# A change to a kernel

A Trainium2 kernel in Tile. Each change is traced through the code before it is run; then its result is given, and at the end why.

## The inputs

From the reference program:

~~~python
D_MODEL = 1024
BATCH = 1
SEQ = 1024
DEPTH = 1
GRID_W = 64
N_HEADS_A = 8
HEAD_DIM = 64
W_ATTN = N_HEADS_A * HEAD_DIM
WIN_H = 8
WIN_W = 16
N_BLOCKS_B = 8
BLOCK_W = 64
W_LRU = N_BLOCKS_B * BLOCK_W
CONV_W = 4
C_LRU = 8.0
SPLITS = (W_ATTN, W_ATTN, W_ATTN, W_ATTN, W_LRU, W_LRU, D_MODEL, D_MODEL)
D_IN = sum(SPLITS)
ALPHA = (2 * DEPTH) ** 0.25
BETA = (8 * DEPTH) ** -0.25
LN_EPS = 1e-5
kernel_name = "hybrid_natten_rglru_deepnorm_encoder"
_drawn_inputs = setup_inputs
def setup_inputs(seed: int = 0) -> dict:
    key = jax.random.key(seed)
    ks = jax.random.split(key, 16)
    f32 = jnp.float32
    D = D_MODEL
    x = jax.random.normal(ks[0], (BATCH, SEQ, D), f32)
    emb_ln_g = 1.0 + 0.01 * jax.random.normal(ks[1], (D,), f32)
    emb_ln_b = 0.01 * jax.random.normal(ks[2], (D,), f32)
    w_in = jax.random.normal(ks[3], (DEPTH, D, D_IN), f32) * D ** -0.5
    rpb = 0.1 * jax.random.normal(ks[4], (DEPTH, N_HEADS_A, 2 * WIN_H - 1, 2 * WIN_W - 1), f32)
    conv_w = jax.random.normal(ks[5], (DEPTH, CONV_W, W_LRU), f32) * CONV_W ** -0.5
    conv_b = 0.01 * jax.random.normal(ks[6], (DEPTH, W_LRU), f32)
    lru_gate_w = jax.random.normal(ks[7], (DEPTH, 2, 2, N_BLOCKS_B, BLOCK_W, BLOCK_W), f32) * BLOCK_W ** -0.5
    lru_gate_b = 0.01 * jax.random.normal(ks[8], (DEPTH, 2, 2, N_BLOCKS_B, BLOCK_W), f32)
    a_c = jax.random.uniform(ks[9], (DEPTH, 2, W_LRU), f32, 0.9, 0.999)
    a_base = a_c ** (1.0 / C_LRU)
    lru_lambda = jnp.log(a_base) - jnp.log1p(-a_base)
    w_branch_attn = jax.random.normal(ks[10], (DEPTH, W_ATTN, D), f32) * (W_ATTN ** -0.5) * BETA
    w_branch_lru = jax.random.normal(ks[11], (DEPTH, W_LRU, D), f32) * (W_LRU ** -0.5) * BETA
    b_merge = 0.01 * jax.random.normal(ks[12], (DEPTH, 2, D), f32)
    w_out = jax.random.normal(ks[13], (DEPTH, D, D), f32) * (D ** -0.5) * BETA
    ln_g = 1.0 + 0.01 * jax.random.normal(ks[14], (DEPTH, D), f32)
    ln_b = 0.01 * jax.random.normal(ks[15], (DEPTH, D), f32)
    return {"x": x, "emb_ln_g": emb_ln_g, "emb_ln_b": emb_ln_b, "w_in": w_in, "rpb": rpb,
            "conv_w": conv_w, "conv_b": conv_b, "lru_gate_w": lru_gate_w, "lru_gate_b": lru_gate_b,
            "lru_lambda": lru_lambda, "w_branch_attn": w_branch_attn, "w_branch_lru": w_branch_lru,
            "b_merge": b_merge, "w_out": w_out, "ln_g": ln_g, "ln_b": ln_b}
def setup_inputs(seed=0):
    import zlib
    import numpy as np
    out = dict(_drawn_inputs(seed))
    spreads = {}
    factors = {'emb_ln_g': 5.257,
     'emb_ln_b': 4.091,
     'rpb': 8.0,
     'conv_b': 5.943,
     'lru_gate_b': 64.0,
     'w_branch_attn': 3.997,
     'b_merge': 35.963,
     'ln_g': 33.115,
     'ln_b': 32.956}
    for name, (base, spread) in spreads.items():
        noise = np.random.default_rng([zlib.crc32(name.encode()), seed]).standard_normal(out[name].shape)
        drawn = base * np.exp(spread * noise) if base else spread * noise
        out[name] = __import__('jax').numpy.asarray(drawn.astype(out[name].dtype))
    for name, factor in factors.items():
        out[name] = (out[name] * factor).astype(out[name].dtype)
    return out
~~~

## The kernel

This version passes the check below. Parts that the changes do not touch are left out, as marked.

~~~python
import itertools
import math
from contextlib import ExitStack
import concourse.bass as bass
import concourse.tile as tile
from concourse import mybir
from concourse._compat import with_exitstack
from concourse.masks import make_identity
F32 = mybir.dt.float32
F32R = mybir.dt.float32r
AF = mybir.ActivationFunctionType
ALU = mybir.AluOpType
P = 128
S = 1024
D = 1024
NK = D // P
H = 8
DH = 64
GR, GC = 16, 64
NT = S // P
HALF = 512
ALPHA = 2.0 ** 0.25
EPS = 1e-5
TWICE = 4.0
C_LRU = 8.0
N_PAIR = 17
WARM = 18, 4, 6
CONV_AT = (14, 31, 52, 73)
GATE_AT = (21, 31, 42, 52, 63, 73, 84, 94)
LATE_AT = (109, 109, 110, 111, 112)
HEAD_AT = 116
LO_POOL = ("a11", "a22")
HI_POOL = ("a12", "s2", "s1", "s3", "s4")
U_PAIRS = (1, 6)
BLOCKS = (1, 0, 6, 2, 3, 4, 5, 7)
SCORES = (0, 1, 2, 5, 6, 7, 3, 4)
PV_LAG = 3
FILL = (16, 20, 20, 20, 20, 20, 20, 20, 12)
BIAS_W = 7 * P
SM_CW, SM_CB, SM_GB, SM_LAM, SM_BM, SM_N = 0, 16, 20, 36, 44, 60
HALVES = ((slice(0, 64), slice(64, P)), (slice(64, P), slice(0, 64)))
TILES = [(slice(0, GR), slice(8 * i, 8 * i + 8)) for i in range(NT)]
def near(t):
    return range(max(t - 1, 0), min(t + 2, NT))
def tiled(ap, n):
    return ap[:, n * HALF:(n + 1) * HALF].rearrange("p (j r c) -> p j r c", r=GR, c=8)
def gridded(ap, n):
    return ap.rearrange("p (r j c) -> p j r c", r=GR, c=8)[:, 4 * n:4 * n + 4]
@with_exitstack
def encoder_kernel(ctx, tc, x, gb1, gb, w_qk, w_v, w_s, w_ba, w_bb, w_gate, smalls, bias, w_out, out):
    nc = tc.nc
    V, A, G, PE, SP = nc.vector, nc.scalar, nc.gpsimd, nc.tensor, nc.sync
    def pool(name, side="left", **kw):
        return tc.alloc_tile_pool(name=name, bufs=1, side=side, reuse_waits="tile", **kw)
    ps0 = tc.alloc_tile_pool(name="ps0", bufs=4, space=bass.MemoryType.PSUM, reuse_waits="tile")
    psg = tc.alloc_tile_pool(name="psg", bufs=1, space=bass.MemoryType.PSUM, reuse_waits="tile")
    banks = [ps0]
    dram = tc.alloc_tile_pool(name="dram", bufs=1, space=bass.MemoryType.DRAM)
    cst = pool("cst")
    hb = pool("hb")
    wsp = pool("wsp")
    hts = [pool(f"ht{c}") for c in (4, 3, 1, 2)]
    hb12 = pool("hb12", "right")
    turns = []
    places = itertools.chain((0, 1, 2, 3, 0, 1, 2, 0, 2, 3, 1), itertools.cycle((2, 3, 0, 1)))
    def bank(name):
        if turns:
            return banks[0].tile([P, HALF], F32, tag=next(turns[0]), bufs=2, name=name)
        if banks[0] is ps0:
            return ps0.tile([P, HALF], F32, tag=f"b{next(places)}", bufs=1, name=name)
        return banks[0].tile([P, HALF], F32, tag="bank", name=name)
    h_d = dram.tile([NT, P, D], F32, name="h_d")
    v_d = dram.tile([4, P, NT, 4 * DH], F32, name="v_d")
    q_d = dram.tile([H // 2, P, 2, S], F32, name="q_d")
    k_d = dram.tile([H // 2, P, 2, S], F32, name="k_d")
    rs_d = dram.tile([H, NT, P], F32, name="rs_d")
    za_d = dram.tile([4, P, S], F32, name="za_d")
    zb_d = dram.tile([4, P, S], F32, name="zb_d")
    yb_d = dram.tile([4, P, S], F32, name="yb_d")
    ga_d = dram.tile([NK, P, S], F32, name="ga_d")
    gb_d = dram.tile([NK, P, S], F32, name="gb_d")
    ident = cst.tile([P, P], F32, name="ident")
    make_identity(nc, ident[:])
    eps_t = cst.tile([P, 1], F32, name="eps_t")
    V.memset(eps_t[:], EPS)
    eps_z = cst.tile([P, 1], F32, name="eps_z")
    V.memset(eps_z[:], EPS * TWICE * TWICE)
    smh = cst.tile([P, SM_N], F32, name="smh")
    warm = cst.tile([P, 1], F32, name="warm")
    A.activation(warm[:], eps_t[:], AF.Sqrt)
    sm = cst.tile([P, SM_N], F32, name="sm")
    def pair(pl, shape, name, **kw):
        return [pl.tile(shape, F32R, name=f"{name}_{c}", **({**kw, "tag": kw["tag"] + c} if "tag" in kw else kw))
                for c in "hl"]
    B11 = pair(hb, [P, 4, HALF], "b11")
    B21 = pair(hb, [P, 4, HALF], "b21")
    B22 = pair(hb, [P, 4, HALF], "b22")
    B12 = pair(hb12, [P, 4, HALF], "b12")
    blocks = [[B11, B12], [B21, B22]]
    def lo_of(eng, lo, full, hi):
        eng.tensor_tensor(lo, full, hi.bitcast(F32), ALU.subtract)
    def mm3(o, ops, quantum=None, first=True, last=True):
        prods = [p for (lh, ll), (rh, rl) in ops for p in ((lh, rh), (ll, rh), (lh, rl))]
        for i, (a, b) in enumerate(prods):
            PE.matmul(o, a, b, start=first and i == 0, stop=last and i == len(prods) - 1,
                      skip_group_check=not (first and last))
            if quantum and i % quantum == quantum - 1:
                yield
    def run(gen):
        for _ in gen:
            pass
    OPS = ("a11", "a12", "s2", "s1", "s3", "s4", "a22")
    INTO = dict(s2="a11", s3="a11", a22="a11", s4="s1")
    wpl = pool("wpl", "right")
    ln = pool("ln", "right")
    order = tc.manual_schedule(engines={V.engine, A.engine, G.engine, SP.engine})
    order.__enter__()
    v_tags = [f"w{o}{c}" for o in OPS for c in "hl"] + ["a11", "a22"]
    wv = [[wsp.tile([P, HALF], F32R, tag=t, bufs=2 if t == "a22" else 1, name=f"wv{c}{k}")
           for k, t in enumerate(v_tags[8 * c:8 * c + 8])] for c in range(2)]
    gb_t = [[wsp.tile([P, HALF], F32, tag=f"s{2 * z + c + 1}", name=f"gb{z}{c}") for c in range(2)] for z in range(2)]
    wvs = [hts[0].tile([P, 4, HALF], F32, tag="ht4" + c, name=f"wvs{c}") for c in "hl"]
    gb_row = hts[2].tile([16, P], F32, tag="ht1h", name="gb_row")
    gb_col = hts[2].tile([P, 16], F32, tag="ht1l", name="gb_col")
    zero = wsp.tile([P, P], mybir.dt.bfloat16, tag="a21", name="zero")
    V.memset(zero[:], 0.0)
    clock = bank("clock")
    qk_s, qk_w = {}, {}
    def qk_load(m):
        qk_s[m] = wpl.tile([P, NK, P], F32, tag="ws", bufs=1, name=f"wqk{m}_s")
        SP.dma_start(qk_s[m][:], w_qk[m])
    def qk_hi(m):
        qk_w[m] = pair(wpl, [P, NK, P], f"wqk{m}", tag="w", bufs=2)
        A.copy(qk_w[m][0][:], qk_s[m][:])
    def qk_lo(m):
        hi, lo = qk_w[m]
        lo_of(G, lo[:], qk_s.pop(m)[:], hi[:])
    def qk_prep(m):
        qk_hi(m)
        qk_lo(m)
    xs, sts = {}, {}
    def load_x(i):
        xs[i] = ln.tile([P, D], F32, tag="x", bufs=5, name=f"x{i}")
        if i == 0:
            for sl in halves:
                SP.dma_start(xs[i][:, sl], x[i][:, sl])
        else:
            SP.dma_start(xs[i][:], x[i])
    def load_wv(c):
        SP.dma_start(wvs[c // 2][:, 2 * (c % 2):2 * (c % 2) + 2, :], w_v[:, 2 * c:2 * c + 2, :])
    def wv_hi(k):
        A.copy(wv[0][k][:], wvs[k // 4][:, k % 4, :])
    def wv_lo(k):
        lo_of(G, wv[1][k][:], wvs[k // 4][:, k % 4, :], wv[0][k][:])
    def warm_up(n):
        for _ in range(n):
            PE.matmul(clock[:, :P], zero[:], zero[:], start=True, stop=True)
    gps = [[psg.tile([P, HALF], F32, name=f"gps{z}{c}") for c in range(2)] for z in range(2)]
    halves = [slice(c * HALF, (c + 1) * HALF) for c in range(2)]
    def gb_spread(z, c):
        for k in range(4):
            r = 8 * z + 4 * c + k
            PE.transpose(gps[z][c][:, k * P:(k + 1) * P], gb_col[:, r:r + 1].to_broadcast([P, P]), ident[:])
    def gb_copy(z, c):
        A.copy(gb_t[z][c][:], gps[z][c][:])
    def ln_stats(i):
        st, mv, e = (ln.tile([P, n], F32, tag=f"ln{n}{c}", bufs=2, name=f"ln{i}{c}")
                     for n, c in ((12, "t"), (2, "m"), (4, "e")))
        sts[i] = st, mv, e[:, 3:4], e[:, 0:3]
        sd, ve = sts[i][2:]
        for c in range(2):
            V.bn_stats(st[:, 6 * c:6 * c + 6], xs[i][:, halves[c]])
        V.bn_aggr(mv[:], st[:].rearrange("p (c s) -> p c s", c=2))
        V.tensor_scalar(ve[:, 0:1], mv[:, 1:2], EPS, -0.5, ALU.add, ALU.mult)
    def ln_root(i):
        st, mv, sd, ve = sts[i]
        A.activation(sd, mv[:, 1:2], AF.Sqrt, bias=eps_t[:])
    def ln_sums(i):
        ln_stats(i)
        ln_root(i)
    def ln_rstd(i):
        st, mv, sd, ve = sts[i]
        V.reciprocal(sd, sd)
        V.tensor_scalar(ve[:, 1:2], sd, sd, ve[:, 0:1], ALU.mult, ALU.mult)
        V.tensor_scalar(sd, ve[:, 1:2], 1.5, sd, ALU.add, ALU.mult)
    def ln_v(i, c):
        z, (st, mv, sd, ve), sl = xs[i], sts[i], halves[c]
        V.scalar_tensor_tensor(z[:, sl], z[:, sl], mv[:, 0:1], gps[0][c][:], ALU.subtract, ALU.mult)
        if c == 0:
            ln_rstd(i)
        V.scalar_tensor_tensor(z[:, sl], z[:, sl], sd, gps[1][c][:], ALU.mult, ALU.add)
    def ln_scale(i):
        z, (st, mv, sd, ve) = xs[i], sts[i]
        ln_rstd(i)
        V.tensor_scalar(ve[:, 2:3], mv[:, 0:1], -1.0, sd, ALU.mult, ALU.mult)
        A.activation(z[:], z[:], AF.Identity, bias=ve[:, 2:3], scale=sd)
    def ln_g(i):
        z = xs[i]
        for c in range(2):
            for w, op in enumerate((ALU.mult, ALU.add)):
                G.tensor_tensor(z[:, halves[c]], z[:, halves[c]], gb_t[w][c][:], op)
    def keep(i):
        SP.dma_start(h_d[i], xs[i][:])
    tps = {}
    def turn(i, kk):
        tp = tps[i, kk] = bank(f"tp{i}_{kk}")
        for k4 in range(4):
            k = 4 * kk + k4
            PE.transpose(tp[:, k4 * P:(k4 + 1) * P], xs[i][:, k * P:(k + 1) * P], ident[:])
    def ti(i):
        return slice((i % 4) * P, (i % 4 + 1) * P)
    def tp4(i, kk):
        return tps[i, kk][:].rearrange("p (k t) -> p k t", k=4)
    def turn_hi(i, kk):
        A.copy(blocks[kk][i // 4][0][:, :, ti(i)], tp4(i, kk))
    def turn_lo(i, kk):
        hi, lo = blocks[kk][i // 4]
        lo_of(V, lo[:, :, ti(i)], tp4(i, kk), hi[:, :, ti(i)])
    Ts = {}
    tt = {}
    def f(t, i):
        return t[:, :, ti(i)].bitcast(F32)
    def t_full(i):
        tag = ("a22", "a21", "a12", "a22")[i - 4]
        tt[i, 3] = wsp.tile([P, 4, P], F32, tag=tag, bufs=2 if tag == "a22" else 1, name=f"t3_{i}")[:]
        t12 = ln.tile([P, 2, 4, P], F32, tag="x", bufs=5, name=f"t12_{i}")
        tt[i, 1], tt[i, 2] = t12[:, 0], t12[:, 1]
        t1, t2, t3 = (tt[i, c] for c in (1, 2, 3))
        A.copy(t3, tp4(i, 0))
        V.tensor_tensor(t1, tp4(i, 0), f(B11[0], i), ALU.subtract)
        V.tensor_tensor(t1, t1, f(B11[1], i), ALU.subtract)
        V.tensor_tensor(t2, tp4(i, 1), t1, ALU.subtract)
        V.tensor_tensor(t3, tp4(i, 1), t3, ALU.subtract)
    def t_last(i):
        t4 = tt[i, 4] = tt[i, 2]
        V.tensor_tensor(t4, f(B21[0], i), t4, ALU.subtract)
        V.tensor_tensor(t4, t4, f(B21[1], i), ALU.add)
    def t_hi(i, *cs):
        for c in cs:
            A.copy(Ts[c][0][:, :, ti(i)], tt[i, c])
    def t_lo(i, *cs):
        for c in cs:
            lo_of(G, Ts[c][1][:, :, ti(i)], tt[i, c], Ts[c][0][:, :, ti(i)])
    vos, vn = {}, {}
    def v_part(i, kind, ks):
        if i not in vos:
            vos[i], vn[i] = bank(f"v{i}"), 0
        for k in ks:
            a = blocks[k // 4][i // 4][kind == "a"][:, k % 4, ti(i)]
            PE.matmul(vos[i][:], a, wv[kind == "w"][k][:], start=vn[i] == 0, stop=vn[i] == 23)
            vn[i] += 1
    outs = {}
    def v_hi(i):
        vs = outs["v", i] = ln.tile([P, H, 2, DH], F32R, tag="vs", bufs=2, name=f"vs{i}")
        A.copy(vs[:, :, 0, :], vos[i][:].rearrange("p (h d) -> p h d", d=DH))
    def v_lo(i):
        vs = outs["v", i]
        lo_of(V, vs[:, :, 1, :], vos.pop(i)[:].rearrange("p (h d) -> p h d", d=DH), vs[:, :, 0, :])
    def v_store(i):
        SP.dma_start(v_d[:, :, i, :].rearrange("h p c -> p h c"),
                     outs.pop(("v", i))[:].rearrange("p (h e) z d -> p h (e z d)", e=2).bitcast(F32))
    qos = {}
    def q_part(m, n, cols=slice(0, HALF)):
        if (m, n) not in qos:
            qos[m, n] = bank(f"q{m}_{n}")
        run(mm3(qos[m, n][:, cols], [([t[:, 4 * kk + k, :] for t in qk_w[m]], [t[:, k, cols] for t in blocks[kk][n]])
                                     for kk in range(2) for k in range(4)]))
    def q_hi(m, n):
        qs = outs["q", m, n] = ln.tile([P, 2, HALF], F32R, tag="vs", bufs=2, name=f"q{m}{n}")
        A.activation(qs[:, 0, :], qos[m, n][:], AF.Copy, scale=0.125)
    def q_lo(m, n):
        qs = outs["q", m, n]
        V.scalar_tensor_tensor(qs[:, 1, :], qos.pop((m, n))[:], 0.125, qs[:, 0, :].bitcast(F32), ALU.mult, ALU.subtract)
    def q_store(m, n):
        qs = outs.pop(("q", m, n))
        SP.dma_start(q_d[m][:, :, halves[n]], qs[:].bitcast(F32))
    s_a, s_w = {}, {}
    def s_load(p, *names):
        for z, o in enumerate(names if p < N_PAIR else ()):
            if p:
                t = wsp.tile([P, 4, P], F32, tag=o, bufs=2 if o == "a22" else 1, name=f"{o}_{p}f")[:]
            else:
                if z == 0:
                    place = dict(pool=ln, tag="x", bufs=5) if o == "a21" else dict(pool=wpl, tag="ws", bufs=1)
                    both = place.pop("pool").tile([P, 2, 4, P], F32, name=f"{o}_{p}f", **place)
                t = both[:, z]
            SP.dma_start(t, w_s[p, ("a11", "a21", "a12", "a22").index(o)])
            s_a[p, o] = t
    def s_sum(p, *names):
        for o in names if p < N_PAIR else ():
            a, b, op = dict(s1=("a21", "a22", ALU.add), s2=("s1", "a11", ALU.subtract),
                            s3=("a11", "a21", ALU.subtract), s4=("a12", "s2", ALU.subtract))[o]
            t = s_a[p, o] = wsp.tile([P, 4, P], F32, tag=o, name=f"{o}_{p}f")[:]
            V.tensor_tensor(t, s_a[p, a], s_a[p, b], op)
    def s_hi(p, o):
        if p < N_PAIR:
            s_w[p, o] = pair(wsp, [P, 4, P], f"w{o}_{p}", tag="w" + o)
            (G.tensor_copy if p and o in HI_POOL else A.copy)(s_w[p, o][0][:], s_a[p, o])
    def s_lo(p, o):
        if p < N_PAIR:
            hi, lo = s_w[p, o]
            lo_of(G if p and o in LO_POOL else V, lo[:], s_a[p, o], hi[:])
    K0, K1, KS, BOTH = range(4), range(4, 8), range(8), range(2)
    A.dma_start(gb_row[:], gb1.rearrange("o z (r f) -> (o z r) f", f=P))
# ... lines 305 to 389 left out
    pst = tc.alloc_tile_pool(name="pst0", bufs=4, space=bass.MemoryType.PSUM, reuse_waits="tile")
# ... lines 391 to 393 left out
    def turned_in(i, kk):
        banks[0] = pst
        turn(i, kk)
        turn_hi(i, kk)
        banks[0] = ps0
    def tile_in(i):
        for kk in BOTH:
            turned_in(i, kk)
    def tile_lo(i):
        for kk in BOTH:
            turn_lo(i, kk)
    def ln_next(i):
        ln_sums(i)
        ln_scale(i)
        ln_g(i)
# ... lines 409 to 436 left out
    tile_lo(4)
    ln_next(7)
    v_part(3, "a", KS)
    t_full(4)
    v_hi(3)
    v_lo(3)
    v_store(3)
    keep(6)
    q_part(0, 0, slice(256, HALF))
    tile_in(5)
    q_hi(0, 0)
    t_hi(4, 2, 1, 3)
    t_lo(4, 2, 1, 3)
    tile_lo(5)
    q_lo(0, 0)
    q_store(0, 0)
    keep(7)
    t_full(5)
    q_part(1, 0)
    q_hi(1, 0)
    q_lo(1, 0)
    q_store(1, 0)
    t_hi(5, 2, 1, 3)
    t_lo(5, 2, 1, 3)
    for kind in "hwa":
        v_part(4, kind, KS)
    tile_in(6)
    v_hi(4)
    tile_lo(6)
    v_lo(4)
    v_store(4)
    t_full(6)
    t_hi(6, 2, 1, 3)
    t_lo(6, 2, 1, 3)
    for kind in "hwa":
        v_part(5, kind, KS)
    s_load(0, "a11", "a12")
    tile_in(7)
    v_hi(5)
    tile_lo(7)
    v_lo(5)
    v_store(5)
    t_full(7)
    t_hi(7, 2, 1, 3)
    t_lo(7, 2, 1, 3)
    s_load(0, "a21", "a22")
    s_load(1, "a21")
    for kind in "hwa":
        v_part(6, kind, KS)
    v_hi(6)
    v_lo(6)
    v_store(6)
    s_load(1, "a12")
    s_sum(0, "s1", "s2", "s3", "s4")
    for kind in "hwa":
        v_part(7, kind, KS)
    v_hi(7)
    v_lo(7)
    v_store(7)
    s_load(1, "a11")
    for o in OPS[:3]:
        s_hi(0, o)
        s_lo(0, o)
    q_part(0, 1)
    for o in OPS[3:5]:
        s_hi(0, o)
        s_lo(0, o)
    q_hi(0, 1)
    q_lo(0, 1)
    q_store(0, 1)
    s_load(1, "a22")
    q_part(1, 1)
    for o in OPS[5:]:
        s_hi(0, o)
        s_lo(0, o)
    t_last(4)
    q_hi(1, 1)
    t_hi(4, 4)
    t_last(5)
    q_lo(1, 1)
    q_store(1, 1)
    for i in (5, 6, 7):
        if i > 5:
            t_last(i)
        t_hi(i, 4)
    for i in (7, 4, 5, 6):
        t_lo(i, 4)
    for pl in (ln, wpl, hb12, pst, ps0):
        pl.release()
    psd = tc.alloc_tile_pool(name="psd", bufs=1, space=bass.MemoryType.PSUM, reuse_waits="tile")
    banks[0] = tc.alloc_tile_pool(name="ps6", bufs=6, space=bass.MemoryType.PSUM, reuse_waits="tile")
    ev = pool("ev", "right")
    lru = pool("lru", "right")
    sp = lru.tile([P, 8], F32, name="sp")
    nsp = lru.tile([P, 8], F32, name="nsp")
    t0, t1, t2 = (lru.tile([P, 8], F32, name=f"sp{c}") for c in range(3))
    lam = sm[:, SM_LAM:SM_LAM + 8]
    def decay_rates():
        V.tensor_scalar(smh[:], sm[:], 0.5, None, ALU.mult)
        V.tensor_scalar(t0[:], lam, -1.0, None, ALU.mult)
        V.tensor_tensor(t0[:], lam, t0[:], ALU.min)
        A.activation(t0[:], t0[:], AF.Exp)
        yield
        V.tensor_scalar(t1[:], t0[:], 2.0, None, ALU.add)
        V.reciprocal(t1[:], t1[:])
        V.tensor_tensor(t0[:], t0[:], t1[:], ALU.mult)
        V.tensor_tensor(t1[:], t0[:], t0[:], ALU.mult)
        V.tensor_scalar(t2[:], t1[:], 1.0 / 21.0, 1.0 / 19.0, ALU.mult, ALU.add)
        yield
        for n in (17, 15, 13, 11, 9, 7, 5, 3, 1):
            V.tensor_tensor(t2[:], t2[:], t1[:], ALU.mult)
            V.tensor_scalar(t2[:], t2[:], 1.0 / n, None, ALU.add)
            if n in (15, 11, 7, 3, 1):
                yield
        V.tensor_tensor(t2[:], t2[:], t0[:], ALU.mult)
        V.tensor_scalar(t0[:], lam, -1.0, 0.0, ALU.mult, ALU.max)
        V.scalar_tensor_tensor(t0[:], t2[:], 2.0, t0[:], ALU.mult, ALU.add)
        V.tensor_scalar(sp[:], t0[:], C_LRU, None, ALU.mult)
        V.tensor_scalar(nsp[:], t0[:], -C_LRU, None, ALU.mult)
        yield
    ups, ucs, hsum = {}, {}, {}
    def take_u(m0):
        for m in (m0, m0 + 1):
            up = lru.tile([P, S + 3], F32, tag="up", bufs=2, name=f"up{m}")
            V.memset(up[:, 0:2], 0.0)
            V.memset(up[:, S + 2:S + 3], 0.0)
            ups[m] = up
        def consume(mi, n, add, o):
            dst = gridded(ups[m0 + mi][:, 2:2 + S], n)
            if add is None:
                A.copy(dst, tiled(o[:], 0))
            else:
                V.tensor_tensor(dst, tiled(add[:], 0), tiled(o[:], 0), ALU.add)
            return []
        return consume
    def take_zg(dst, m0, name, col=None):
        def consume(mi, n, add, o, c=None):
            c = o if c is None else c
            if add is not None:
                V.tensor_tensor(c[:], add[:], o[:], ALU.add)
            z = ev.tile([P, HALF], F32, tag="z", bufs=5, name=f"{name}{m0}{mi}{n}")
            def squash():
                bias = {} if col is None else dict(bias=smh[:, col + m0 + mi:col + m0 + mi + 1])
                A.activation(z[:], c[:], AF.Tanh, scale=0.5, **bias)
            def store():
                if col is None:
                    V.scalar_tensor_tensor(z[:], z[:], 1.0, c[:], ALU.add, ALU.mult)
                SP.dma_start(dst[m0 + mi][:, n * HALF:(n + 1) * HALF], z[:])
            return [squash, store]
        return consume
    def take_q():
        def consume(mi, n, add, o, c=None):
            c = o if c is None else c
            if add is not None:
                V.tensor_tensor(c[:], add[:], o[:], ALU.add)
            t = lru.tile([P, 2, HALF], F32R, tag=("us0", "r", "i", "us1")[2 * mi + n], name=f"q2{mi}{n}")
            def high():
                A.activation(t[:, 0, :], c[:], AF.Copy, scale=0.125)
            def store():
                V.scalar_tensor_tensor(t[:, 1, :], c[:], 0.125, t[:, 0, :].bitcast(F32), ALU.mult, ALU.subtract)
                SP.dma_start(q_d[2 + mi][:, :, halves[n]], t[:].bitcast(F32))
            return [high, store]
        return consume
    def take_k(m0):
        def consume(mi, n, add, o, c=None):
            c = o if c is None else c
            if add is not None:
                V.tensor_tensor(c[:], add[:], o[:], ALU.add)
            tag, w = ("uc", S) if (mi, n) == (1, 1) else ("up", S + 3)
            t = lru.tile([P, w], F32R, tag=tag, bufs=2, name=f"k{m0}{mi}{n}")
            hi, lo = t[:, :HALF], t[:, HALF:S]
            def high():
                A.copy(hi, c[:])
            def store():
                lo_of(V, lo, c[:], hi)
                SP.dma_start(k_d[m0 + mi][:, :, halves[n]], t[:, :S].rearrange("p (z f) -> p z f", z=2).bitcast(F32))
            return [high, store]
        return consume
    todo = {}
    def at(slot, pos, f):
        todo.setdefault((slot, pos), []).append(f)
    def conv_stage(t, slot):
        cw = SM_CW + 4 * t
        def begin():
            uc = lru.tile([P, S], F32, tag="uc", bufs=2, name=f"uc{t}")
            gs = ev.tile([P, 4, P], F32, tag="z", bufs=5, name=f"gw{t}")
            SP.dma_start(gs[:], w_gate[t])
            ucs[t] = [uc, [None, None], None, gs]
            A.activation(uc[:], ups[t][:, 0:S], AF.Identity, bias=sm[:, SM_CB + t:SM_CB + t + 1], scale=sm[:, cw:cw + 1])
        def tap(j):
            uc = ucs[t][0]
            V.scalar_tensor_tensor(uc[:], ups[t][:, j:j + S], sm[:, cw + j:cw + j + 1], uc[:], ALU.mult, ALU.add)
        def split(b):
            uc, us = ucs[t][:2]
            own, other = HALVES[b]
            us[b] = lru.tile([P, S], F32R, tag=f"us{b}", name=f"us{t}_{b}")
            A.copy(us[b][own], uc[own])
        def split_lo(b):
            uc, us = ucs[t][:2]
            own, other = HALVES[b]
            lo_of(V if t < 3 or b else G, us[b][other], uc[own], us[b][own])
        def weights():
            gw = ucs[t][2] = pair(lru, [P, 4, P], f"gw{t}", tag="gw")
            A.copy(gw[0][:], ucs[t][3][:])
        def weights_lo():
            hi, lo = ucs[t][2]
            lo_of(G, lo[:], ucs[t][3][:], hi[:])
        at(slot, 1, begin)
        for j in range(1, 4):
            at(slot + j, 1, lambda j=j: tap(j))
        at(slot + 2, 1, weights)
        at(slot + 3, 1, weights_lo)
        at(slot + 5, 1, lambda: split(0))
        at(slot + 6, 0, lambda: split_lo(0))
        at(slot + 6, 1, lambda: split(1))
        at(slot + 7, 0, lambda: split_lo(1))
    def gate_stage(t, d, slot):
        g = {}
        def gates(b):
            uc, us, gw, _ = ucs[t]
            if b == 0:
                for c in "ria":
                    g[c] = lru.tile([P, S], F32, tag=c, name=f"{c}{t}_{d}")
            o = psd.tile([P, 2, HALF], F32, tag="gates", name=f"g{t}{d}{b}")
            for n in range(2):
                for z, w in enumerate(gw):
                    PE.matmul(o[:, n, :], w[:, 2 * d + b, :], us[b][:, n * HALF:(n + 1) * HALF], start=z == 0, stop=z == 1)
            g["o"] = o[:].rearrange("p n f -> p (n f)")
        def sigmoid(b, c):
            own, other = HALVES[b]
            src = own if c == "r" else other
            col = SM_GB + (d * 2 + b) * 4 + t
            A.activation(g[c][own], g["o"][src], AF.Sigmoid, bias=sm[src, col:col + 1])
        def gated_input():
            G.tensor_tensor(g["i"][:], g["i"][:], ucs[t][0][:], ALU.mult)
        def decay():
            A.activation(g["a"][:], g["r"][:], AF.Exp, scale=nsp[:, d * 4 + t:d * 4 + t + 1])
        def growth():
            w = g["w"] = lru.tile([P, S], F32, tag="wh", bufs=2, name=f"w{t}_{d}")
            A.activation(w[:], g["r"][:], AF.Tanh, scale=sp[:, d * 4 + t:d * 4 + t + 1])
        def square():
            A.activation(g["r"][:], g["a"][:], AF.Square)
        def left():
            V.scalar_tensor_tensor(g["w"][:], g["r"][:], 1.0, g["w"][:], ALU.add, ALU.mult)
        def root():
            A.activation(g["w"][:], g["w"][:], AF.Sqrt)
        def tables():
            A.activation(warm[:], eps_t[:], AF.Sigmoid)
        def inputs():
            first = S - 1 if d else 0
            V.memset(g["w"][:, first:first + 1], 1.0)
            G.tensor_tensor(g["w"][:], g["i"][:], g["w"][:], ALU.mult)
        def scan():
            st = -1 if d else 1
            w = g["w"]
            V.tensor_tensor_scan(w[:, ::st], g["a"][:, ::st], w[:, ::st], 0.0, ALU.mult, ALU.add)
            if d == 0:
                hsum[t] = w
        def fetch():
            for n in range(2):
                zs = g["out", n] = ev.tile([P, HALF], F32, tag="z", bufs=5, name=f"zs{t}_{n}")
                SP.dma_start(zs[:], zb_d[t][:, n * HALF:(n + 1) * HALF])
        def total():
            V.tensor_tensor(hsum[t][:], g["w"][:], hsum[t][:], ALU.add)
        def gated(n):
            zs = g["out", n]
            V.tensor_tensor(tiled(zs[:], 0), gridded(hsum[t][:], n), tiled(zs[:], 0), ALU.mult)
            SP.dma_start(yb_d[t][:, n * HALF:(n + 1) * HALF], zs[:])
        for b in range(2):
            at(slot + 2 * b, 1, lambda b=b: gates(b))
            for c in "ri":
                at(slot + 2 * b + 1, 1, lambda b=b, c=c: sigmoid(b, c))
        at(slot + 4, 0, gated_input)
        at(slot + 4, 1, decay)
        at(slot + 5, 1, growth)
        at(slot + 6, 1, square)
        at(slot + 7, 1, left)
        at(slot + 8, 1, root)
        at(slot + 9, 0, tables)
        at(slot + 9, 0, inputs)
        at(slot + 10, 1, scan)
        if d:
            at(slot + 10, 1, fetch)
            at(slot + 11, 1, total)
            for n in range(2):
                at(slot + 12 + n, 0, lambda n=n: gated(n))
    late, b_w, heads = {}, {}, {}
    def late_pools():
        lru.release()
        late["wb"] = pool("wb", "right")
        late["ybp"] = pool("ybp", "right")
        late["yb"] = pair(late["ybp"], [P, 4, S], "yb")
        b_load(1, 0)
    def yb_load(t):
        SP.dma_start(late["yb"][1][:, t, :].bitcast(F32), yb_d[t])
    def yb_hi(t):
        hi, lo = late["yb"]
        A.copy(hi[:, t, :], lo[:, t, :].bitcast(F32))
    def yb_lo(t):
        hi, lo = late["yb"]
        lo_of(V, lo[:, t, :], lo[:, t, :].bitcast(F32), hi[:, t, :])
    def b_load(which, j):
        if j < NK:
            st = b_w[which, j] = ev.tile([P, 4, P], F32, tag="z", bufs=5, name=f"wb{which}{j}")
            SP.dma_start(st[:], (w_ba, w_bb)[which][j])
    def b_split(which, j, eng=None):
        if j < NK:
            st = b_w[which, j]
            hi, lo = b_w[which, j] = pair(late["wb"], [P, 4, P], f"wb{which}{j}", tag="wb", bufs=2)
            if eng is A:
                A.copy(hi[:], st[:])
            else:
                G.tensor_copy(hi[:], st[:])
            lo_of(G, lo[:], st[:], hi[:])
    def head_pool():
        for _ in range(2):
            hts.pop().release()
        late["hd"] = pool("hd", "right")
    def head_start():
        late["hd0"] = pool("hd0", "right")
        load_q(0)
    def load_q(h):
        hd = late["hd" if h % 2 else "hd0"]
        q = hd.tile([P, S], F32R, tag="qs", name=f"qs{h}")
        bt = hd.tile([P, BIAS_W], F32, tag="bias", name=f"bias{h}")
        SP.dma_start(q[:].bitcast(F32), q_d[h // 2][HALVES[h % 2][0]].rearrange("p z s -> (p z) s"))
        SP.dma_start(bt[:], bias[h])
        heads[h] = q, bt
    def load_k(h):
        k = late["hd"].tile([P, 2, S], F32R, tag="ks", bufs=2, name=f"ks{h}")
        SP.dma_start(k[:].rearrange("p z s -> p (z s)").bitcast(F32),
                     k_d[h // 2][HALVES[h % 2][0]].rearrange("p z s -> p (z s)").unsqueeze(1).to_broadcast([DH, 2, 2 * S]))
        heads[h] = heads[h][0], k, heads[h][1]
    def load_head(h):
        if h < H:
            load_q(h)
            load_k(h)
    def gates_a(j):
        return lambda: take_zg(ga_d, 2 * j, "ga", SM_BM)
    def gates_b(j):
        return lambda: take_zg(gb_d, 2 * j, "gb", SM_BM + 8)
    takes = [take_q, lambda: take_u(0), lambda: take_zg(zb_d, 0, "zb"), lambda: take_zg(za_d, 0, "za"), gates_a(0), gates_a(1),
             lambda: take_u(2), gates_b(0), lambda: take_zg(zb_d, 2, "zb"), gates_a(2), gates_b(1),
             lambda: take_k(0), gates_a(3), lambda: take_k(2), lambda: take_zg(za_d, 2, "za"), gates_b(2), gates_b(3)]
    rates = decay_rates()
    for slot in range(8, 16):
        at(slot, 1, lambda: next(rates))
    for t, slot in enumerate(CONV_AT):
        conv_stage(t, slot)
    for n, slot in enumerate(GATE_AT):
        gate_stage(n // 2, n % 2, slot)
    at(LATE_AT[0], 1, late_pools)
    at(LATE_AT[0] + 1, 1, lambda: b_load(1, 1))
    at(LATE_AT[0] + 2, 1, lambda: b_split(1, 0))
    at(LATE_AT[0] + 7, 1, lambda: b_split(1, 1))
    for t, slot in enumerate(LATE_AT[1:]):
        at(slot, 1, lambda t=t: yb_load(t))
        at(slot + 2, 1, lambda t=t: yb_hi(t))
        at(slot + 3, 0, lambda t=t: yb_lo(t))
    at(HEAD_AT, 1, head_pool)
    at(HEAD_AT, 1, lambda: load_k(0))
    at(HEAD_AT, 1, lambda: load_head(1))
    at(HEAD_AT - 3, 1, head_start)
    RHS = dict(a11=B11, s2=T2, s3=T3, s1=T1, a12=B21, a22=T4, s4=B22)
    ue, ub, takers = {}, {}, {}
    def evacuate(p, k):
        if p < 0:
            return []
        bk, take = ub[p], takers[p]
        def u(c):
            ue[c] = ev.tile([P, HALF], F32, tag=f"u{c}", name=f"u{c}_{p}")
            return ue[c][:]
        x = bk["a11"]
        if k == 0:
            A.copy(u(1), x[:])
        elif k == 1:
            return take(0, 0, ue[1], bk["a12"])
        elif k == 2:
            A.copy(u(2), x[:])
        elif k == 3:
            A.copy(u(3), bk["s1"][:])
        elif k == 4:
            return take(1, 1, ue[3], x, **({} if p in U_PAIRS else dict(c=bank(f"c22_{p}"))))
        elif k == 5:
            return take(0, 1, ue[2], bk["s1"])
        else:
            return take(1, 0, None, x)
        return []
    def product(p, k):
        o = OPS[k]
        into = INTO.get(o, o)
        if into == o:
            ub[p][o] = bank(f"{o}_{p}")
        run(mm3(ub[p][into][:], [([t[:, c, :] for t in s_w[p, o]], [t[:, c, :] for t in RHS[o]]) for c in range(4)],
                first=into == o, last=o in ("a12", "s4", "a22")))
    mt = {}
    def g_load(which, j, n, **kw):
        if j < NK:
            g = mt[which, j, n] = ev.tile([P, HALF], F32, name=f"g{which}{j}{n}", **(kw or dict(tag="z", bufs=5)))
            SP.dma_start(g[:], (ga_d, gb_d)[which][j][:, n * HALF:(n + 1) * HALF])
    def b_group(which, j, n, y, o, ks=range(4)):
        yield from mm3(o[:], [([t[:, k, :] for t in b_w[which, j]], [t[k, n][:] if which == 0 else t[:, k, halves[n]] for t in y])
                              for k in ks],
                       quantum=1, first=ks[0] == 0, last=ks[-1] == 3)
    def b_gate(which, j, n, o):
        sl = slice(n * HALF, (n + 1) * HALF)
        g = mt.pop((which, j, n))
        if which == 1:
            m1 = late["m", j, n] = late["mp"].tile([P, HALF], F32, tag=f"m{j}{n}", name=f"m1{j}{n}")
            V.scalar_tensor_tensor(m1[:], g[:], 1.0, o[:], ALU.add, ALU.mult)
        else:
            V.scalar_tensor_tensor(o[:], g[:], 1.0, o[:], ALU.add, ALU.mult)
# ... lines 849 to 864 left out
    for slot in range(7 * N_PAIR + 4):
# ... lines 866 to 896 left out
    pst = tc.alloc_tile_pool(name="pst", bufs=1, space=bass.MemoryType.PSUM, reuse_waits="tile")
    yb = late["yb"]
    yap = pool("yap")
    ya = [{(k, n): yap.tile([P, HALF], F32R, tag=f"y{z}{k}{n}", name=f"ya{z}{k}{n}") for k in range(4) for n in BOTH}
          for z in BOTH]
    at0 = pool("at0")
    acc = [pst.tile([P, HALF], F32, tag=f"acc{g}", name=f"acc{g}") for g in range(2)]
    probs = [[at0.tile([P, P * len(near(t))], F32, name=f"p{z}_{t}") for t in range(NT)] for z in range(2)]
# ... lines 905 to 910 left out
    def load_v(hp):
        if hp < 4:
            vvs[hp] = at0.tile([P, NT, 2, 2 * DH], F32R, tag="vv", bufs=2, name=f"vv{hp}")
            SP.dma_start(vvs[hp][:].rearrange("p b e c -> p b (e c)").bitcast(F32), v_d[hp])
    def score(h, t):
        q, k, _ = heads[h]
        keys = slice(near(t).start * P, near(t).stop * P)
        o = scs[h, t] = pst.tile([P, HALF], F32, tag="s", bufs=2, name=f"s{h}_{t}")
        for z in range(2):
            PE.matmul(o[:, :P * len(near(t))], q[:, t * P:(t + 1) * P], k[:, z, keys], start=z == 0, stop=z == 1)
    def biased(h, t):
        w = P * len(near(t))
        b0 = 0 if t == 0 else 5 * P if t == NT - 1 else 2 * P
        if h not in sums:
            sums[h] = [at0.tile([P, NT], F32, tag=f"sum{c}", bufs=2, name=f"sum{c}{h}") for c in "ms"]
        o = scs.pop((h, t))
        s = scs[h, t] = at0.tile([P, 3 * P], F32, tag="sc", bufs=2, name=f"sc{h}_{t}")
        V.tensor_tensor_reduce(s[:, :w], o[:, :w], heads[h][2][:, b0:b0 + w], -1.0, 3.0e38, ALU.add, ALU.min,
                               accum_out=sums[h][0][:, t:t + 1])
    def exped(h, t):
        w = P * len(near(t))
        A.activation(probs[h % 2][t][:], scs.pop((h, t))[:, :w], AF.Exp, bias=sums[h][0][:, t:t + 1], scale=-1.0,
                     accum_out=sums[h][1][:, t:t + 1])
    def turned(h, b):
        tp = tps[h, b] = pst.tile([P, HALF], F32, tag="tp", bufs=2, name=f"pt{h}_{b}")
        for n, t in enumerate(near(b)):
            z = near(t).index(b)
            PE.transpose(tp[:, n * P:(n + 1) * P], probs[h % 2][t][:, z * P:(z + 1) * P], ident[:])
    def span(b):
        a = P if b in (4, 6) else 0
        return slice(a, a + P * len(near(b)))
    def turned_hi(h, b):
        pt = pts[h, b] = wide[b] if b in wide else pair(at0, [P, 3 * P], f"pt{h}_{b}", tag="pt", bufs=3)
        A.copy(pt[0][:, span(b)], tps[h, b][:, :P * len(near(b))])
    def turned_lo(h, b):
        pt = pts[h, b]
        lo_of(V, pt[1][:, span(b)], tps.pop((h, b))[:, :P * len(near(b))], pt[0][:, span(b)])
    def values(h, b):
        lo, hi = P * near(b).start, P * near(b).stop
        for z, pt in enumerate(pts.pop((h, b))):
            if b in (1, 6) and z == 0:
                cuts = [(b // 4, 0, 0, HALF)]
            elif b in (3, 4):
                cuts = [(0, 256, 0, 256), (1, 0, 256, 256)]
            else:
                cuts = [(b // 4, lo % HALF, P if b == 6 else 0, hi - lo)]
            for g, d, a, w in cuts:
                PE.matmul(acc[g][:, d:d + w], vvs[h // 2][:, b, h % 2, :], pt[:, a:a + w],
                          start=b in (1, 6) and z == 0, stop=z == 1 and b == (4, 7)[g])
    def finish_a(h, g):
        rsb["t", g] = ev.tile([P, HALF], F32, tag=f"u{1 + g}", name=f"pvt{h}_{g}")
        A.copy(rsb["t", g][0:64], acc[g][64:128, :])
    def finish_v(h, g):
        hp, e = divmod(h, 2)
        if hp not in attns:
            attns[hp] = at0.tile([P, S], F32, tag="attn", name=f"attn{hp}")
        V.tensor_tensor(attns[hp][64 * e:64 * e + 64, g * HALF:(g + 1) * HALF], acc[g][0:64, :], rsb["t", g][0:64], ALU.add)
    def sums_inverted(h):
        V.reciprocal(sums[h][1][:], sums[h][1][:])
    def sums_turned(h, tp):
        sums[h].append(tp)
        PE.transpose(tp[0:NT, 3 * P:], sums[h][1][:], ident[:])
    def sums_out(h):
        r = at0.tile([NT, P], F32, tag="rs", bufs=2, name=f"rs{h}")
        A.copy(r[:], sums[h][2][0:NT, 3 * P:])
        SP.dma_start(rs_d[h], r[:])
    def sums_in(h):
        hp, e = divmod(h, 2)
        if e == 0:
            rsb[hp] = at0.tile([P, S], F32, tag="rsb", name=f"rsb{hp}")
        row = rs_d[h].rearrange("t q -> (t q)").rearrange("(o f) -> o f", o=1)
        SP.dma_start(rsb[hp][64 * e:64 * e + 64, :], row.broadcast_to([64, S]))
    def load_za(hp):
        gates[hp] = at0.tile([P, S], F32, tag="za", name=f"za{hp}")
        SP.dma_start(gates[hp][:], za_d[hp])
    def gate(hp, n):
        G.tensor_tensor(gates[hp][:, halves[n]], gates[hp][:, halves[n]], rsb[hp][:, halves[n]], ALU.mult)
    def gated(h, n):
        hp = h // 2
        at_, (hi, lo) = attns[hp][:, halves[n]], [t[hp, n][:] for t in ya]
        G.tensor_tensor(at_, at_, gates[hp][:, halves[n]], ALU.mult)
        G.tensor_copy(hi, at_)
        lo_of(G, lo, at_, hi)
    def last_half(g):
        h, hp = H - 1, H // 2 - 1
        def product(n):
            at_ = attns[hp][:, halves[n]]
            V.tensor_tensor(at_, at_, gates[hp][:, halves[n]], ALU.mult)
            A.copy(ya[0][hp, n][:], at_)
        def low(n):
            lo_of(V, ya[1][hp, n][:], attns[hp][:, halves[n]], ya[0][hp, n][:])
        if g == 0:
            return [lambda: finish_a(h, 0), lambda: finish_v(h, 0)]
        return [lambda: (finish_a(h, 1), product(0)), lambda: (finish_v(h, 1), low(0)), lambda: (product(1), low(1))]
    pending = []
    def filler():
        for j in range(1, NK):
            after = (1, j + 1) if j + 1 < NK else (0, 0)
            if j > 1:
                b_load(*after)
            for n in range(2):
                g_load(1, j + 1, n)
                o = pst.tile([P, HALF], F32, tag="mb", bufs=2, name=f"mb1{j}{n}")
                yield from b_group(1, j, n, yb, o)
                pending.append(lambda j=j, n=n, o=o: b_gate(1, j, n, o))
                if n == 0:
                    pending.append(lambda after=after: b_split(*after))
# ... lines 1018 to 1020 left out
    for unit in range(-NT, H * NT + PV_LAG):
        h, c = divmod(unit, NT)
        before, b = divmod(unit - 1, NT)
# ... lines 1024 to 1070 left out
        if unit == H * NT:
# ... lines 1072 to 1075 left out
            def w_load(o, c):
                k, n = ("b11", "b12", "b21", "b22").index(o) // 2 * 4 + c, int(o[2]) - 1
                t = raw[o, c] = wop.tile([P, HALF], F32, tag=f"{o}{c}", name=f"w{o}_{c}")
                SP.dma_start(t[:], w_out[k * P:(k + 1) * P, halves[n]])
# ... lines 1080 to 1088 left out
    def job(slot, f, *args):
        jobs.setdefault(slot, []).append(lambda: f(*args))
    RING = ("mb", "mb", "s", "tp", "acc0", "s", "tp", "acc1")
    def ring(slot, name):
        tag = RING[slot % 8]
        return pst.tile([P, HALF], F32, tag=tag, bufs=1 if tag[0] == "a" else 2, name=name)
    def place(key, pl, tag, kind=F32R, **kw):
        return pl.tile([P, HALF], kind, tag=tag, name="".join(map(str, key)), **kw)
    def high(o, c, src, pl, tag, **kw):
        t = hi[o, c] = place((o, "h", c), pl, tag, **kw)
        A.copy(t[:], src)
    def low(o, c, src, pl, tag, eng=V):
        t = lo[o, c] = place((o, "l", c), pl, tag)
        lo_of(eng, t[:], src, hi[o, c][:])
    def minus(out_, a, b, eng=V):
        eng.tensor_tensor(out_, a, b, ALU.subtract)
    def merge(slot):
        j, n = divmod(slot, 2)
        c, o, m = j % 4, got[slot], late["m", j, n]
        b_gate(0, j, n, o)
        dst = m if j < 4 and n else o
        V.tensor_tensor(dst[:], o[:], m[:], ALU.add)
    def split(slot):
        j, n = divmod(slot, 2)
        c, o, m = j % 4, got[slot], late["m", j, n]
        if n == 0:
            name = ("a11", "a12")[j // 4]
            high(name, c, o[:], ap, f"{name}h{c}")
            A.copy(m[:], o[:])
        elif j >= 4:
            high("a22", c, o[:], late["mp"], f"m{j}1")
    def split_lo(slot):
        j, n = divmod(slot, 2)
        c = j % 4
        if j < 4 and n:
            t = raw["s3", c] = place(("s3", c), ap, f"s3l{c}", F32)
            minus(t[:], late["m", c, 0][:], late["m", c, 1][:], G)
            return
        name = (("a11",), ("a12", "a22"))[j // 4][n]
        if name == "a12":
            low(name, c, late["m", j, 0][:], ap, f"{name}l{c}", G)
        else:
            low(name, c, got[slot][:], ap, f"{name}l{c}")
    def second(c, o):
        V.tensor_tensor(late["m", c, 1][:], late["m", c, 1][:], o[:], ALU.add)
        minus(o[:], o[:], raw["s3", c][:])
        high("s2", c, o[:], late["mp"], f"m{c}0")
    def fourth(c, o):
        low("s2", c, o[:], ap, f"s2l{c}")
        minus(o[:], late["m", c + 4, 0][:], o[:])
        high("s4", c, o[:], late["mp"], f"m{c + 4}0")
    def fourth_lo(c, o):
        low("s4", c, o[:], wop, f"s4l{c}")
# ... lines 1142 to 1146 left out
    for slot in range(16):
# ... lines 1148 to 1155 left out
    def t1(c):
        t = raw["t1", c] = place(("t1", c), wop, f"t1{c}", F32)
        minus(t[:], raw["b12", c][:], raw["b11", c][:], G)
    def t2(c):
        t = raw["t2", c] = place(("t2", c), yap, f"y0{c}1", F32)
        minus(t[:], raw["b22", c][:], raw["t1", c][:], G)
    def t3(c):
        t = raw["t3", c] = raw["b12", c]
        minus(t[:], raw["b22", c][:], t[:], G)
    def t4(c):
        t = raw["t4", c] = raw["b21", c]
        minus(t[:], t[:], raw["t2", c][:])
    def w_high(o, c, pl, tag, **kw):
        high(o, c, raw[o, c][:], pl, tag, **kw)
    spare, homes = [(wop, "spare")], {}
    def w_low(o, c, full, *home):
        homes[o, c] = spare.pop()
        spare.append(home)
        low(o, c, full[:], *homes[o, c], G)
    def z_load(p, r, n, pl, tag, **kw):
        z = zs[p, r, n] = pl.tile([P, HALF], F32, tag=tag, name=f"z{p}{r}{n}", **kw)
        SP.dma_start(z[:], h_d[p + 4 * r][:, halves[n]])
    def gb_load(c, n):
        t = gbs[c, n] = late["wb"].tile([P, HALF], F32, tag="wb" + "hl"[c], bufs=2, name=f"gb{c}{n}")
        SP.dma_start(t[:], gb[n][:, c, :])
# ... lines 1181 to 1216 left out
    def small(name, n, tag, bufs):
        return zp.tile([P, n], F32, tag=tag, bufs=bufs, name=name)
    def seen(p, r, n, src):
        pieces = [slice(0, 256), slice(256, HALF)] if (p, r) == (3, 1) else [slice(0, HALF)]
        if (p, r) not in stats:
            stats[p, r] = small(f"st{p}{r}", 12 * len(pieces), f"st{len(pieces)}", 7)
        st = stats[p, r]
        for c, part in enumerate(pieces):
            c += n * len(pieces)
            V.bn_stats(st[:, 6 * c:6 * c + 6], src[:, part])
    def newton(mv, name, other, eng=V):
        sd, ve = small(f"sd{name}", 1, "sd", 2), small(f"ve{name}", 3, "ve", 2)
        A.activation(sd[:], mv[:, 1:2], AF.Sqrt, bias=eps_z[:])
# ... lines 1230 to 1232 left out
        else:
            V.tensor_scalar(ve[:, 0:1], mv[:, 1:2], EPS * TWICE * TWICE, -0.5, ALU.add, ALU.mult)
        next(other, None)
        V.reciprocal(sd[:], sd[:])
        next(other, None)
        V.tensor_scalar(ve[:, 1:2], sd[:], sd[:], ve[:, 0:1], ALU.mult, ALU.mult)
        next(other, None)
        V.tensor_scalar(sd[:], ve[:, 1:2], 1.5, sd[:], ALU.add, ALU.mult)
        for _ in other:
            pass
        return sd, ve
    def mean_var(p, r):
        mv = small(f"mv{p}{r}", 2, "mv", 2)
        V.bn_aggr(mv[:], stats[p, r][:].rearrange("p (c s) -> p c s", s=6))
        return mv
# ... lines 1248 to 1260 left out
    IN_BANK = {(0, 0): 33, (1, 0): 34, (0, 1): 40}
    def finished_in_bank(p, r):
        w, z = banksW[p], zs[p, r, 1]
        V.tensor_tensor(w[:], w[:], gbs[0, 1][:], ALU.mult)
        V.tensor_tensor(z[:], w[:], gbs[1, 1][:], ALU.add)
        SP.dma_start(out[p + 4 * r][:, halves[1]], z[:])
    for (p, r), slot in IN_BANK.items():
        job(slot, finished_in_bank, p, r)
    def begun(z, o):
        V.scalar_tensor_tensor(z[:], z[:], ALPHA * TWICE, o[:], ALU.mult, ALU.add)
    def added(z, o):
        V.tensor_tensor(z[:], z[:], o[:], ALU.add)
    def first(p):
        begun(zs[p, 0, 0], banksX[p])
    def upper_left(p):
        added(zs[p, 0, 0], banksW[p])
        seen(p, 0, 0, zs[p, 0, 0])
    def upper_right(p):
        added(zs[p, 0, 1], banksW[p])
        seen(p, 0, 1, zs[p, 0, 1])
        finished(p, 0)
    def lower_right(p):
        if p < 3:
            added(zs[p, 1, 1], banksX[p])
            seen(p, 1, 1, zs[p, 1, 1])
            return
        x = banksX[p]
        begun(zs[p, 1, 0], x)
        V.tensor_tensor(x[:], zs[p, 1, 1][:], x[:], ALU.add)
        seen(p, 1, 1, x)
    def lower_left(p):
        begun(zs[p, 1, 0], banksX[p])
        seen(p, 1, 0, zs[p, 1, 0])
        finished(p, 1)
    LAST = [("s3", "t3", 0), ("s3", "t3", 1), ("a22", "t4", 0), ("s3", "t3", 2), ("a22", "t4", 1), ("s3", "t3", 3),
            ("a22", "t4", 2), ("a22", "t4", 3)]
    PLAN = [("a11", "b11", range(4)), ("a12", "b21", range(4)), ("s2", "t2", range(4)), ("s1", "t1", (0, 1)),
            ("s4", "b22", (0, 1)), ("s1", "t1", (2, 3)), ("s4", "b22", (2, 3))]
    plan = [(a, b, p) for a, b, ps in PLAN for p in ps] + LAST
    EVAC = dict(a11=first, a12=upper_left, s2=lambda p: begun(zs[p, 0, 1], banksX[p]),
# ... lines 1301 to 1303 left out
    def o_product(a, b, p, o, cols=slice(0, HALF), **kw):
        rows = slice(p * P, (p + 1) * P)
        run(mm3(o, [((hi[a, c][:, rows], lo[a, c][:, rows]), (hi[b, c][:, cols], lo[b, c][:, cols])) for c in range(4)],
                **kw))
    for slot in range(16 + len(plan)):
# ... lines 1309 to 1315 left out
        if slot == 16:
            zp = pool("zp")
            eps_h = zp.tile([P, 1], F32, name="eps_h")
# ... lines 1319 to 1351 left out
    def scaled():
        for n, part in pieces:
            o = (w, x)[n][:, part]
            V.scalar_tensor_tensor(o, o, mv[:, 0:1], gbs[0, n][:, part], ALU.subtract, ALU.mult)
            yield
# ... lines 1357 to 1364 left out
def _bias_layout():
# ... lines 1366 to 1368 left out
    R = np.arange(GR)[:, None, None, None, None]
# ... lines 1370 to 1379 left out
def kernel(**inputs):
# ... lines 1381 to 1423 left out
    for name, a in args.items():
        a = np.ascontiguousarray(a)
        arrays[f"in_{name}_dram"] = a
        aps.append(nc.dram_tensor(f"in_{name}_dram", a.shape, mybir.dt.from_np(a.dtype), kind="ExternalInput").ap())
    o = nc.dram_tensor("out_0_dram", (NT, P, D), F32, kind="ExternalOutput").ap()
# ... lines 1429 to 1438 left out
~~~

## The check

Each version is built for the chip and then run in the instruction-level simulator with its race detector on. The run must end, and the outputs must be finite and agree with the reference within bounds. A version can fail by a data race, a semaphore race, a deadlock, NaN or inf, wrong values, a read of memory that it has not written, or a refusal by the build. The simulator fills memory that was never written with NaN and refuses most reads of bytes that still belong to an earlier tile. Tile gives a tile its slot at its first write; tiles of one tag take their slots in the order in which the code first writes them, while other ready work may be reordered; a deadlock over slots is found when the kernel is built.

## Change 1, to the kernel above

~~~diff
--- before.py
+++ after.py
@@ -25,7 +25,7 @@
 C_LRU = 8.0
 N_PAIR = 17
 WARM = 18, 4, 6
-CONV_AT = (14, 31, 52, 73)
+CONV_AT = (14, 31, 52, 70)
 GATE_AT = (21, 31, 42, 52, 63, 73, 84, 94)
 LATE_AT = (109, 109, 110, 111, 112)
 HEAD_AT = 116
@@ -634,7 +634,7 @@
         def split_lo(b):
             uc, us = ucs[t][:2]
             own, other = HALVES[b]
-            lo_of(V if t < 3 or b else G, us[b][other], uc[own], us[b][own])
+            lo_of(V, us[b][other], uc[own], us[b][own])
         def weights():
             gw = ucs[t][2] = pair(lru, [P, 4, P], f"gw{t}", tag="gw")
             A.copy(gw[0][:], ucs[t][3][:])
@@ -644,8 +644,9 @@
         at(slot, 1, begin)
         for j in range(1, 4):
             at(slot + j, 1, lambda j=j: tap(j))
-        at(slot + 2, 1, weights)
-        at(slot + 3, 1, weights_lo)
+        ready = slot + 2 if t < 3 else GATE_AT[5] + 3
+        at(ready, 1, weights)
+        at(ready + 1, 1, weights_lo)
         at(slot + 5, 1, lambda: split(0))
         at(slot + 6, 0, lambda: split_lo(0))
         at(slot + 6, 1, lambda: split(1))
~~~

### Trace

1. The hunks in order.
- `CONV_AT[3]` goes from 73 to 70, so every `conv_stage(3, …)` job except `weights` and `weights_lo` moves three slots earlier. It touches `uc` (bufs 2), `z` (bufs 5), `us0`, `us1` (one buffer each) and `ups[3]`.
- `split_lo` always uses V. The only case that alters is t = 3, b = 0.
- `weights` and `weights_lo` take `ready`. It is `slot + 2` for t < 3, as before, and `GATE_AT[5] + 3` = 76 for t = 3. It touches `gwh`, `gwl` and the last read of `gs`.

2. New schedule for t = 3, from `at(slot, 1, begin)` onward: begin 70, taps 71, 72, 73, `split(0)` (75, 1), `split_lo(0)` (76, 0), `weights` (76, 1), `split(1)` (76, 1), `split_lo(1)` (77, 0), `weights_lo` (77, 1). For t = 0 the weights stay at 16 and 17; for t = 2 at 54 and 55. `ready` is consumed at once by `at`, so no lambda binds it late.

3. Is `ups[3]` complete at slot 70? `take_u(2)` is entry 6 of `takes`. Its products occupy slots 42 to 48, and evacuation has to stay close behind because later products accumulate into the same banks. The dispatch lines (866 to 896) are left out, yet twenty slots of margin remain. The taps read the same `up3`, which is now released sooner for the `take_k(0)` tiles near slot 88.

4. Does `uc3` collide with a live `uc`? With two buffers it follows `uc1`. The last reader of `uc1` is `gated_input` of gate (1, 1), at 52 + 4 = 56. `uc2` is still read at 73 + 4 = 77, but occupies the other buffer. The later `take_k` tiles tagged `uc` come after both, in unchanged order.

5. Do the early splits overwrite `us0` or `us1` before gate (2, 1) reads them? That stage starts at 73: `gates(0)` at 73 reads `us[0]`, and `gates(1)` at 75 reads `us[1]`. `split(0)` at 75 follows the first; `split(1)` at 76 follows the second. Within slot 75 the conv job is registered before `gates(1)`, but it writes only `us0`, which that matmul does not use. The placement holds by one slot for `us1`.

6. `gw` has one buffer per half and is read by both `gates(0)` and `gates(1)` of (2, 1). The default `slot + 2` would be 72, ahead of both reads. `GATE_AT[5] + 3` gives 76, after the read at 75. On A, the weights copy waits for the PE matmuls of 75. Those need the `gates` PSUM tile freed by `sigmoid(0, …)` at 74, earlier on A. No edge points back to A at 76, so no cycle forms here. Gate (3, 0) first reads `gw` and `us` at 84, well after 77.

7. `gs` is now held in `z` from 70 to 77 instead of 73 to 76. Could five later `z` tiles be first written before its readers, making A wait for a copy behind it on A? A gating pair makes four `z` tiles, at k = 1, 4, 5 and 6. Pairs 9 and 10 are both gating pairs, so seven consecutive slots hold four such first writes whatever the evacuation lag. For slots 70 through 76 that means at most four plus `gs`, which is exactly five buffers. `fetch` runs at 62 and 83, the next `b_load` at 109, and `gs2` was last read at 55; none adds to the window.

8. A fifth `z` could come at 77, on A, before `weights_lo`. If handed `gs`'s buffer, it waits for G. `weights_lo` needs `weights` (A, 76), the PE matmuls of 75 and earlier G work, including `gated_input` at (77, 0), whose sigmoids are on A at 76. None needs that fifth tile, so this could cost a stall but closes no loop.

9. Is the moved subtraction legal on V? `us[b][other]` is SBUF; both inputs, `uc[own]` and `us[b][own]`, start at the same partition, 0 for b = 0. The Trainium skill's page "VectorE: DVE Perf Modes" advises that two SBUF inputs start in one quadrant, which they do. The output at partition 64 has the form V already uses for t < 3. It comes after `split(0)`, which writes the high half it reads. The arithmetic is the same fp32 subtraction.

10. Is `uc3` final at `split(0)`? `tap(3)` is at 73 and the split at 75, with Tile ordering the V-to-A edge. Both halves of `us0` are written, by A and by V, before slot 84.

11. Weighing: no fault was met. The riskiest access is the `gw` rewrite at 76, closed by `ready = … GATE_AT[5] + 3` against `gates(1)` at 75. Next is the longer-held `gs`, closed by the count of four. Unseen dispatch lines leave a small remainder. The forecast is that the build succeeds and the values are unchanged.

Verdict before the run: it passes the check (chance of passing: 89 in 100).

### Result

The version passed the check.

## Why change 1 passed

A near version deadlocked:

~~~text
DeadlockException: Deadlock detected!
Tile gw3_h_2881 (needed by I-2883, InstTensorCopy from kernel.py::640) is waiting for a slot of tag 'gwh' of pool 'lru' (bufs=1); all of that tag's slots are held by gw2_h_2415.
If the tiles on a line above must be live at the same time, raise bufs= for their tag or give some of them another tag.
  line 1429, in kernel: with tile.TileContext(nc, schedule_with_timeline_sim=True) as tc:
~~~

From that version to this one:

~~~diff
--- before.py
+++ after.py
@@ -645,6 +645,7 @@
         for j in range(1, 4):
             at(slot + j, 1, lambda j=j: tap(j))
-        at(slot + 2, 1, weights)
-        at(slot + 3, 1, weights_lo)
+        ready = slot + 2 if t < 3 else GATE_AT[5] + 3
+        at(ready, 1, weights)
+        at(ready + 1, 1, weights_lo)
         at(slot + 5, 1, lambda: split(0))
         at(slot + 6, 0, lambda: split_lo(0))
~~~

With `CONV_AT[3]` at 70, the default `slot + 2` would put the t = 3 `weights` job at slot 72. `gate_stage(2, 1)` starts at 73 and reads `gw2` in `gates(0)` at 73 and `gates(1)` at 75. Tag `gwh` has one slot, since pool `lru` is built with `bufs=1`. The message names exactly that pair: `gw3_h_2881`, needed by the copy in `weights`, waits while `gw2_h_2415` holds the slot.

The likely ring, partly inferred since the message does not list it, runs through A's fixed order. The copy at 72 waits for the matmuls at 75. Those need the single `gates` tile of `psd`, which is freed by `sigmoid(0, …)` at 74, and that stands on A behind the copy.

`ready = slot + 2 if t < 3 else GATE_AT[5] + 3` gives 76 for t = 3, so on A the copy follows the sigmoids of 74 and its wait can be met. `weights_lo` follows at 77, and the first matmul that reads `gw3` is at 84. In the kernel before the change the job stood at 75, also behind the sigmoids of 74.

The deciding rule comes from the code (one slot per tag, A in written order) and the message.

On a chip. No chip run of this version is shown, and a pass in the simulator leaves that open.

The trace in hindsight. The forecast was right, and by the true cause. Step 6 decided it: it put the default at 72, ahead of both reads of `gw`, and showed that the wait at 76 points to the sigmoids of 74, earlier on A. Two details are false. Step 3 puts the `take_k(0)` tiles "near slot 88"; `take_k(0)` is entry 11 of `takes`, so its products occupy slots 77 to 83 and its first `up` tile comes well before 88, though still after `tap(3)` at 73. Step 8 says of `gated_input`, "whose sigmoids are on A at 76"; they are at `slot + 2 * b + 1`, so 74 and 76, both still ahead of it. The conclusion stands. Steps 3, 7 and 8 leaned on left-out dispatch and evacuation order. The pass settles that the `z` window and the earlier `uc`, `us0` and `us1` splits cause no failure in this check; whether A stalls at 77 is not run.

To carry over. When a producer job is moved earlier in a manually ordered queue, check each single-slot tag it first writes: every remaining reader of the old tile must be able to finish without work that stands later on that same queue.
